# A change to a kernel

A Trainium2 kernel in raw Bass. Each change is traced through the code before it is run; then its result is given, and at the end why.

## The inputs

From the reference program:

~~~python
D_MODEL = 1024
BATCH = 1
SEQ = 256
DEPTH = 2
GRID_W = 64
CTX_LEN = 256
N_MIXERS = 2
N_A_LAYERS = (DEPTH + 1) // 2
N_B_LAYERS = DEPTH // 2
D_FF = 2816
N_MOD = 9
EPS = 1e-6
ROPE_BASE = 10000.0
Q_BLOCK = 128
NEG_INF = -1e30
A_HEADS = 8
A_HEAD_DIM = 64
A_V_DIM = 2 * A_HEAD_DIM
A_QKV_COLS = 3 * A_HEADS * A_V_DIM
A_WIDTH = A_HEADS * A_V_DIM
B_Q_HEADS = 16
B_KV_HEADS = 4
B_HEAD_DIM = 64
B_GROUP = B_Q_HEADS // B_KV_HEADS
B_QKV_COLS = (B_Q_HEADS + 2 * B_KV_HEADS) * B_HEAD_DIM
B_WIDTH = B_Q_HEADS * B_HEAD_DIM
WINDOW = 128
BAND_BLOCK = 128
HEAD_DIM = 64
NORM_EPS = 1e-6
RWKV_HEADS = 8
RWKV_WIDTH = RWKV_HEADS * HEAD_DIM
RWKV_DECAY_RANK = 64
RWKV_ICLR_RANK = 64
RWKV_GATE_RANK = 128
RWKV_GN_EPS = 64e-5
NSA_Q_HEADS = 8
NSA_KV_GROUPS = 2
NSA_CMP_LEN = 32
NSA_CMP_STRIDE = 16
NSA_CMP_HIDDEN = 256
NSA_SEL_BLOCK = 64
NSA_SEL_TOPN = 16
NSA_WINDOW = 512
NSA_FORCE_SCORE = 1e9
SWA_Q_HEADS = 8
SWA_KV_HEADS = 2
SWA_WINDOW = 128
REL_BUCKETS = 32
PEER_HEADS = 8
def setup_inputs(seed=0):
    out = dict(first_inputs(seed))
    for name, value in second_inputs(seed + 1).items():
        if name != "x":
            out[name + "_2"] = value
    return out
def setup_inputs(seed=0):
    import zlib
    import numpy as np
    out = dict(_drawn_inputs(seed))
    spreads = {}
    factors = {'b_q_gain': 6.371,
     'b_k_gain': 6.087,
     'b_sink': 8.0,
     'ln2_w_2': 3.203,
     'lnf_w_2': 2.844,
     'rwkv_k_k_2': 4.841,
     'rwkv_ln_w_2': 4.67,
     'rwkv_ln_b_2': 4.17,
     'nsa_pe_k_2': 7.796,
     'swa_sinks_2': 7.122}
    for name, (base, spread) in spreads.items():
        noise = np.random.default_rng([zlib.crc32(name.encode()), seed]).standard_normal(out[name].shape)
        drawn = base * np.exp(spread * noise) if base else spread * noise
        out[name] = __import__('jax').numpy.asarray(drawn.astype(out[name].dtype))
    for name, factor in factors.items():
        out[name] = (out[name] * factor).astype(out[name].dtype)
    return out
~~~

## The kernel

This version passes the check below. Parts that the changes do not touch are left out, as marked.

~~~python
import math
from contextlib import ExitStack
import numpy as np
import concourse.bass as bass
from concourse import mybir
P = 128
F32 = mybir.dt.float32
F32R = mybir.dt.float32r
U32 = mybir.dt.uint32
I32 = mybir.dt.int32
ALU = mybir.AluOpType
ACT = mybir.ActivationFunctionType
AX = mybir.AxisListType.X
D = 1024
DC = D // P
LAT, CTX = 256, 256
TOK = LAT + CTX
# ... lines 18 to 24 left out
A_HEADS = 8
# ... lines 26 to 30 left out
CH = 64
# ... lines 32 to 38 left out
W_TILE = 16
W_SLOTS = 3
GROUP = W_TILE // 2
SPLITS = 4
HALF = FC // 2
HALF_GROUPS = HALF * (2 * DC + DC) // GROUP
GATED_GROUPS = 2 * HALF * DC // GROUP
ABREAST = 4
assert GROUP == DC
# ... lines 48 to 54 stand in the diff
PARTNERS = [32 * b + 16 * a + i for a in range(2) for b in range(2) for i in range(16)]
B_COLS = [D, D + P, *range(0, D, P)]
B_ORDER = [8 * (c // 4) + 4 * x + c % 4 for c in range(8) for x in range(2)]
N_ORDER = [4 * x + u for u in range(4) for x in range(2)]
def by_head(order, a, axis, width=HD):
# ... lines 60 to 62 left out
def weight_plan():
    plan = []
    def add(name, layer, row, col, width=1):
        if len(plan) % W_TILE + width > W_TILE:
            while len(plan) % W_TILE:
                plan.append(None)
        plan.append((name, layer, row, col, width))
        plan.extend(["+"] * (width - 1))
    def align():
        while len(plan) % W_TILE:
            plan.append(None)
    def ffn(which, layer):
        align()
        for part in range(0, FC, HALF):
            if part == 0:
                columns = ABREAST_OF(which, layer)
                for k in range(DC):
                    for half, j in columns:
                        add(f"ffn_{which}_wi", layer, k * P, half * FF + j * P)
                    while len(plan) % GROUP:
# ... lines 83 to 86 left out
            for j in range(part or ABREAST, part + HALF):
# ... lines 88 to 90 left out
            for m in range(DC):
                for f in range(part, part + HALF):
# ... lines 93 to 103 left out
    for half in range(2):
# ... lines 105 to 117 left out
    square("b_w_o", 0, range(0, D, P), abreast=4)
    ffn("post", 1)
    align()
# ... lines 121 to 128 stand in the diff
        for name in ("nsa_ck", "nsa_cv"):
            for k in range(16):
                add(name + "_w1", l, k * P, 0, 2)
        square("nsa_ck_w2", l, [0], 2 * P)
        square("nsa_cv_w2", l, [0], 2 * P)
        for k in range(DC):
            add("w_in", l, k * P, IN["nvw"], 2)
        square("w_in", l, range(IN["sq"], IN["sv"], P))
        square("w_in", l, [IN["sv"]])
        square("w_in", l, range(IN["gates"], IN["gates"] + D, P))
        align()
        for m in range(DC):
            for i, name in enumerate(("w_br_a", "w_br_b", "w_br_c")):
                if i:
                    square("w_in", l, [IN["gates"] + i * D + m * P])
# ... lines 144 to 152 left out
    while len(plan) % W_TILE:
        plan.append(None)
    return plan
PLAN = weight_plan()
ASIDE = {PLAN.index((*first, width)) // W_TILE + i: at + i
         for l in range(2) for first, width, at, n in ((("nsa_ck_w1", l, 0, 0), 2, 0, 3), (("peer_wq", l, 0, 0), 1, 3, 6))
         for i in range(n)}
IN_RING = [n for n in range(len(PLAN) // W_TILE) if n not in ASIDE]
NTH = {n: i for i, n in enumerate(IN_RING)}
# ... lines 162 to 240 left out
class Signal:
    def __init__(self, sem, unit=1):
        self.sem, self.unit, self.seen = sem, unit, {}
    def due(self, eng, n=1):
        self.seen[id(eng)] = self.seen.get(id(eng), 0) + n
        return self.unit * self.seen[id(eng)]
class Ring:
    def __init__(self, full, free, bufs):
        self.full, self.free, self.bufs = full, free, bufs
        self.claimed, self.taken = 0, 0
    def given_back(self, n=1):
        return max(self.claimed + n - len(self.bufs), 0)
# ... lines 253 to 256 left out
    def claim(self):
        self.claimed += 1
        return self.bufs[(self.claimed - 1) % len(self.bufs)]
# ... lines 260 to 262 left out
def model_kernel(nc, wstream, adastream, adafirst, cond, cond_cols, vecs, consts, onehots, tokens, peer_uv, out):
    ctx = ExitStack()
    with ctx:
        def sem(name):
            return ctx.enter_context(nc.semaphore(name))
        def sb(name, shape, dt=F32):
            return ctx.enter_context(nc.sbuf_tensor(name, shape, dt))
        def signal(name, unit=1):
# ... lines 271 to 276 stand in the diff
        ada_t = sb("ada_t", [P, 2, D])
        cst = sb("cst", [P, N_CONST])
        vec = sb("vec", [P, N_VEC])
# ... lines 280 to 284 left out
        with ExitStack() as split:
            def part(name, *shape):
                return split.enter_context(nc.sbuf_tensor(name, [P, *shape], F32R))
            h_hi, h_lo = part("h_hi", DC, TOK), part("h_lo", DC, TOK)
            w_hi, w_lo = part("w_hi", SPLITS, GROUP * P), part("w_lo", SPLITS, GROUP * P)
            hid_hi, hid_lo = part("hid_hi", HALF, TOK), part("hid_lo", HALF, TOK)
        with ExitStack() as split:
            part("under_bias", 16 * 3 * P)
            merged_hi = part("merged_hi", DC, LAT)
            part("under_w", 2 * SPLITS * GROUP * P)
# ... lines 295 to 300 stand in the diff
            at, width = CONST_AT[name]
            w = w or width
            return cst[:, at + i * w:at + (i + 1) * w]
        def v(name, i=0, w=1):
            at = VEC_AT[name][0] + i
            return vec[:, at:at + w]
        ident, ones, bones = const("ident"), const("ones"), const("bones")
        eps = const("eps")
        class Carve:
            def __init__(self, at=0):
                self.at = at
            def __call__(self, *shape):
                n = int(np.prod(shape))
                a = arena[:, self.at:self.at + n]
# ... lines 315 to 329 left out
        w_full = [sem(f"w_full{i}") for i in range(W_SLOTS)]
        aside_full = [sem(f"aside_full{i}") for i in range(9)]
        aside = [arena[:, ARENA - (i + 1) * W_TILE * P:ARENA - i * W_TILE * P] for i in range(3)]
# ... lines 333 to 342 left out
        xn_ready = signal("xn_ready")
# ... lines 344 to 346 left out
        h_ready = signal("h_ready")
        hid_ready = signal("hid_ready")
        act_chain, dve_chain, pool_chain = sem("act_chain"), sem("dve_chain"), sem("pool_chain")
        D_ = ring("psd", [ps[:, i, :] for i in range(4)])
        A_ = ring("psa", [ps[:, 4 + i, :] for i in range(4)])
        phases = {}
        def end_phase(eng):
            n = phases[id(eng)] = phases.get(id(eng), 0) + 1
            eng.drain().then_inc(phase_done, 1)
            eng.wait_ge(phase_done, 4 * n)
        class Stepper:
# ... lines 358 to 365 left out
            def reached(self, n):
                self.eng.wait_ge(self.chain, n)
        IN_ROWS = (3, 4, 5)
        class Weights:
            def __init__(self, pe):
                self.pe, self.at, self.owed, self.tile, self.used = pe, 0, 0, None, 0
            def next(self, *key, width=1):
                while PLAN[self.at] in (None, "+"):
                    self.at += 1
                assert PLAN[self.at] == (*key, width), (PLAN[self.at], key, width)
                tile, b = divmod(self.at, W_TILE)
                if self.tile != tile:
                    self.wait_for(*key, width=width)
                    if self.tile is not None and self.tile not in ASIDE:
                        self.owed += 1
                    if ASIDE.get(self.tile) in IN_ROWS:
                        self.used += 1
                    self.tile = tile
                self.at += 1
                return self.standing(*key, width=width)
            def standing(self, *key, width=1):
                tile, b = divmod(PLAN.index((*key, width)), W_TILE)
                if tile in ASIDE:
                    return aside[ASIDE[tile]][:, b * P:(b + width) * P]
                return wt[:, NTH[tile] % W_SLOTS, b * P:(b + width) * P]
            def wait_for(self, *key, width=1):
                tile = PLAN.index((*key, width)) // W_TILE
                if tile in ASIDE:
                    self.pe.wait_ge(aside_full[ASIDE[tile]], 16 * (key[1] + 1))
                else:
                    self.pe.wait_ge(w_full[NTH[tile] % W_SLOTS], 16 * (NTH[tile] // W_SLOTS + 1))
            def go_to(self, *key, width=1):
                self.at = PLAN.index((*key, width))
            def go_on_behind(self, *key, owed, width=1):
                self.go_to(*key, width=width)
                self.tile, self.owed = self.at // W_TILE, owed
# ... lines 402 to 408 left out
            def mm(o, lhsT, rhs, start=True, stop=True, inc=None, **kw):
                ins = pe.matmul(o, lhsT, rhs, start=start, stop=stop, **kw)
                if inc is not None:
                    ins.then_inc(inc, 1)
                elif W.used and not start:
                    ins.then_inc(aside_used, 1)
                    W.used -= 1
                elif W.owed and not start:
                    ins.then_inc(w_free, 1)
                    W.owed -= 1
                return ins
            return mm
        def pe_project(pe, W, mm, name, l, cols, T, ring_of, src, parts_ready=False):
            for n, c in enumerate(cols):
                r = ring_of(n)
                pe.wait_ge(r.free, r.given_back())
# ... lines 425 to 431 stand in the diff
            pe.wait_ge(A_.free, A_.given_back())
            bank = A_.claim()
            for k in range(DC):
# ... lines 435 to 451 left out
        def dve_scaled(dve, step, k, T, l, which):
            for r in range(T // LAT):
                seg = slice(r * LAT, (r + 1) * LAT)
                step(dve.tensor_scalar(hT[:, k, seg], xT[:, k, seg], mod[:, l, (3 * which + 1) * DC + k, r:r + 1], None,
                                       ALU.mult))
        def pe_parts(pe, mm, T, idle=0, square=square_of, summed=SUMMED):
# ... lines 458 to 487 left out
        def dve_normed_chunk(dve, dst, k, seg, gain):
            return dve.scalar_tensor_tensor(out=dst, in0=xT[:, k, seg], scalar=gain, in1=rstd[:, seg],
                                            op0=ALU.mult, op1=ALU.mult)
# ... lines 491 to 497 stand in the diff
                ins = act.activation(seg, seg, ACT.Identity, bias=mod[:, l, 3 * which * DC + k, r:r + 1],
                                     scale=mod[:, l, (3 * which + 1) * DC + k, r:r + 1])
            return ins
        def dve_residual(dve, step, m, l, which, T, last, nxt=None, square=square_of, summed=SUMMED):
            dve.wait_ge(D_.full, D_.filled())
            bank = D_.take()
            for r in range(T // LAT):
                seg = xT[:, m, r * LAT:(r + 1) * LAT]
                ins = dve.scalar_tensor_tensor(out=seg, in0=bank[:, r * LAT:(r + 1) * LAT],
                                               scalar=mod[:, l, (3 * which + 2) * DC + m, r:r + 1], in1=seg,
# ... lines 508 to 519 left out
        SPLIT_END = 2 * DC * TOK + 2 * SPLITS * GROUP * P
# ... lines 521 to 532 left out
        h_hi_ready = signal("h_hi_ready")
        raw_ready = signal("raw_ready")
        def groups_of(name, layer, cols, col=0):
            first = PLAN.index((name, layer, 0, col, 1))
            assert first % W_TILE == 0
            return range(first // GROUP, first // GROUP + cols // P * DC // GROUP)
        def raw_group(g):
            return wt[:, NTH[g // 2] % W_SLOTS, (g % 2) * GROUP * P:(g % 2 + 1) * GROUP * P]
        class SplitHi:
# ... lines 542 to 545 left out
            def ahead(self):
                if self.left:
                    g = self.left.pop(0)
                    n = NTH[g // 2]
                    self.act.wait_ge(w_full[n % W_SLOTS], 16 * (n // W_SLOTS + 1))
                    self.act.wait_ge(split_ring.free, split_ring.given_back())
                    hi, _ = split_ring.claim()
                    self.act.activation(hi, raw_group(g), ACT.Copy).then_inc(w_hi_ready.sem, 1)
        split_done = [0]
        class SplitLo:
# ... lines 556 to 559 left out
            def ahead(self):
                if self.left:
                    g = self.left.pop(0)
                    self.dve.wait_ge(w_hi_ready.sem, w_hi_ready.due(self.dve))
                    hi, lo = split_ring.bufs[split_done[0] % SPLITS]
# ... lines 565 to 572 left out
        class SplitWeights:
            def __init__(self, pe, W):
                self.pe, self.W, self.group, self.owed = pe, W, None, 0
            def next(self, *key, width=1):
                W = self.W
                while PLAN[W.at] in (None, "+"):
                    W.at += 1
                assert PLAN[W.at] == (*key, width), (PLAN[W.at], key)
                group, b = divmod(W.at, GROUP)
                if self.group != group:
                    self.pe.wait_ge(split_ring.full, split_ring.filled())
                    self.bufs = split_ring.take()
                    if self.group is not None:
                        self.owed += 1
                    self.group = group
                W.at += 1
                return [w[:, b * P:(b + width) * P] for w in self.bufs]
            def mm(self, o, pairs, start, stop, inc):
                for i, (a, b) in enumerate(pairs):
                    ins = self.pe.matmul(o, a, b, start=start and i == 0, stop=stop and i == len(pairs) - 1)
                if inc is not None:
                    ins.then_inc(inc, 1)
                elif self.owed and not start:
                    ins.then_inc(split_ring.free, 1)
                    self.owed -= 1
# ... lines 598 to 607 left out
        def pe_by_chunk(pe, SW, columns, T, key, before=lambda k: None, amid=lambda k: None, behind=lambda k: None, early=lambda: None):
            def high(k, c, bank):
                hi, lo = SW.next(*key(k, c))
                SW.mm(bank[:, 0:T], ((hi, h_hi[:, k, 0:T]), (lo, h_hi[:, k, 0:T])), k == 0, False, None)
                return hi
            for k in range(DC - 1):
                before(k)
                pe.wait_ge(h_hi_ready.sem, h_hi_ready.due(pe))
# ... lines 616 to 620 left out
                pe.wait_ge(h_ready.sem, h_ready.due(pe))
# ... lines 622 to 626 left out
            pe.wait_ge(h_hi_ready.sem, h_hi_ready.due(pe))
            for i in range(0, len(columns), 2):
                ws = [high(k, c, bank) for c, _, bank in columns[i:i + 2]]
                if i == 0:
                    pe.wait_ge(h_ready.sem, h_ready.due(pe))
# ... lines 632 to 669 left out
        def dve_low(dve, k, T):
            dve.wait_ge(h_hi_ready.sem, h_hi_ready.due(dve))
            dve.tensor_tensor(h_lo[:, k, 0:T], hT[:, k, 0:T], h_hi[:, k, 0:T].bitcast(F32),
                              ALU.subtract).then_inc(h_ready.sem, 1)
        def dve_xn(dve, k, T):
            dve.tensor_tensor(hT[:, k, 0:T], xT[:, k, 0:T], rstd[:, 0:T], ALU.mult).then_inc(xn_ready.sem, 1)
# ... lines 676 to 739 left out
        def act_first_norm(act, step, groups, T):
# ... lines 741 to 743 left out
            def tokens(k):
                act.wait_ge(xn_ready.sem, xn_ready.due(act))
                act.wait_ge(mod_set, k + 1)
                step(modulate(act, 0, 0, T, k))
                act.activation(h_hi[:, k, 0:T], hT[:, k, 0:T], ACT.Copy).then_inc(h_hi_ready.sem, 1)
# ... lines 749 to 761 left out
        def act_split_norm(act, groups, l, sub, T, abreast=False):
            weights = SplitHi(act, groups, BEGUN, BEGUN)
            for k in range(DC):
                act.wait_ge(xn_ready.sem, xn_ready.due(act))
                for r in range(T // LAT):
                    seg = slice(r * LAT, (r + 1) * LAT)
                    ins = act.activation(h_hi[:, k, seg], hT[:, k, seg], ACT.Identity,
                                         bias=mod[:, l, 3 * sub * DC + k, r:r + 1])
                ins.then_inc(h_hi_ready.sem, 1)
# ... lines 771 to 773 left out
        def dve_split_norm(dve, step, groups, l, sub, T, abreast=False):
            weights = SplitLo(dve, step, groups, BEGUN, BEGUN)
            dve.wait_ge(rstd_ready.sem, rstd_ready.due(dve))
            for k in range(DC + 2):
                if k < DC:
                    if k == DC - 1:
                        dve_scaled(dve, step, k, T, l, sub)
                    dve.tensor_tensor(hT[:, k, 0:T], hT[:, k, 0:T], rstd[:, 0:T], ALU.mult).then_inc(xn_ready.sem, 1)
                if k >= 2:
                    j = k - 2
                    dve.wait_ge(h_hi_ready.sem, h_hi_ready.due(dve))
                    for r in range(T // LAT):
                        seg = slice(r * LAT, (r + 1) * LAT)
# ... lines 787 to 789 left out
                    ins.then_inc(h_ready.sem, 1)
# ... lines 791 to 799 left out
        def pe_ffn(pe, W, mm, which, l, T, idle=0, first=False):
            SW = SplitWeights(pe, W)
# ... lines 802 to 841 left out
        def act_ffn(act, step, which, l, sub, T, following, first=False):
# ... lines 843 to 854 left out
            def hidden(j):
                act.wait_ge(raw_ready.sem, raw_ready.due(act))
                act.activation(hid_hi[:, j, 0:T], hid_raw[:, 0:T], ACT.Copy).then_inc(hid_hi_ready.sem, 1)
# ... lines 858 to 876 left out
        def dve_ffn(dve, step, which, l, sub, T, following, ada=(), nxt=None, first=False):
# ... lines 878 to 881 left out
            def raw():
# ... lines 883 to 926 left out
        def pool_swapped(pool, n):
            for i in range(n):
                pool.wait_ge(qn_ready.sem, qn_ready.due(pool))
                qn, turned = qn_bufs[i % 2], swap_bufs[i % 2]
                for a in range(4):
                    src, dst = (slice(32 * b, 32 * b + 32) for b in (a, a ^ 1))
                    pool.dma_start(turned[dst, :], qn[src, :]).then_inc(swapped[i % 2].sem, 16)
        def act_squared(act, step, T):
# ... lines 935 to 938 left out
            raw, sq = raw_ring.claim(), sqh_ring.claim()
            act.activation(raw[:, 0:T], bank[:, 0:T], ACT.Copy).then_inc(raw_ring.full, 1)
# ... lines 941 to 952 left out
        def dve_normed(dve, step, i, out_, gain, T):
            dve.wait_ge(raw_ring.full, raw_ring.filled())
            dve.wait_ge(rs_ring.full, rs_ring.filled())
            raw, r, qn = raw_ring.take(), rs_ring.take(), qn_bufs[i % 2]
# ... lines 957 to 965 left out
        def dve_turned(dve, step, i, out_):
            dve.wait_ge(swapped[i % 2].sem, swapped[i % 2].due(dve))
            o, turned = out_[:, 0:LAT], swap_bufs[i % 2]
# ... lines 969 to 972 left out
        def pe_a_qkv(pe, W, mm):
            SW = SplitWeights(pe, W)
# ... lines 975 to 1060 left out
        A_UNITS = [(h, q) for q in range(4) for h in range(A_HEADS)]
        LAG = 3
        U = Carve()
        a_probs = [U(2, TOK) for _ in range(3)]
        a_mixed = [U(TOK) for _ in range(3)]
        turned = [U(4, P) for _ in range(4)]
# ... lines 1067 to 1077 left out
        SA, SB, SN = Attention("a"), Attention("b"), Attention("n")
        def keys_of(q):
            return (0, TOK) if q < QT else (LAT, TOK)
        def pe_a_attend(pe, W, mm):
            n = len(A_UNITS)
            for i in range(n + LAG + 1):
                if i < n:
                    h, q = A_UNITS[i]
                    k0, k1 = keys_of(q)
                    if i >= 2:
                        pe.wait_ge(SA.raised, i - 1)
# ... lines 1089 to 1093 left out
                if LAG <= i < n + LAG:
# ... lines 1095 to 1097 left out
                    pe.wait_ge(SA.even, u + 1)
                    for j in range((k1 - k0) // P):
                        ins = pe.transpose(t[:, j * P:(j + 1) * P], a[:, j * P:(j + 1) * P], ident)
                    ins.then_inc(SA.turned, 1)
                if i > LAG:
# ... lines 1103 to 1106 left out
                    pe.wait_ge(SA.kept, u + 1)
                    if u >= 2:
                        pe.wait_ge(SA.stored, u - 1)
# ... lines 1110 to 1115 left out
            pe.wait_ge(SA.stored, n)
# ... lines 1117 to 1128 left out
        def act_a_attend(act, step):
            n = len(A_UNITS)
            for i in range(n + LAG):
                if i >= LAG:
# ... lines 1133 to 1135 left out
                    act.wait_ge(SA.turned, u + 1)
                    act.activation(turned[u % 4][:, 0:w // P, :],
                                   turn_banks[u % 2][:, 0:w].rearrange("p (a b) -> p a b", b=P),
                                   ACT.Copy).then_inc(SA.kept, 1)
                if i < n:
                    k0, k1 = keys_of(A_UNITS[i][1])
                    w = k1 - k0
                    act.wait_ge(SA.peaked, i + 1)
# ... lines 1144 to 1146 left out
                    ins.then_inc(SA.raised, 1)
                if n <= i < n + 2:
                    h = i - n
                    act.wait_ge(SA.stored, A_UNITS.index((h, 3)) + 1)
                    act_head_square(act, step, h)
        def dve_a_attend(dve, step):
            n = len(A_UNITS)
            for i in range(n + LAG + 2):
                if i < n:
                    k0, k1 = keys_of(A_UNITS[i][1])
                    dve.wait_ge(SA.scored, i + 1)
                    dve.tensor_reduce(nmax[:, i % 8, :], a_banks[i % 2][:, :, 0:k1 - k0], AX, ALU.max,
                                      negate=True).then_inc(SA.peaked, 1)
                if 1 <= i < n + 1:
                    u = i - 1
                    rs = rsum[:, u % 8, :]
                    dve.wait_ge(SA.raised, u + 1)
                    dve.reciprocal(rs, rs).then_inc(a_inverse, 1)
                if i >= LAG + 2:
                    x = i - LAG - 2
                    h, q = A_UNITS[x]
                    dve.wait_ge(SA.valued, x + 1)
                    dve.tensor_copy(oT[:, h, q * P:(q + 1) * P], value_banks[x % 2][:, 0:P]).then_inc(SA.stored, 1)
                if 2 <= i < n + 2:
# ... lines 1171 to 1175 left out
                    dve.scalar_tensor_tensor(out=a[:, 0:w], in0=p[:, 0, 0:w], scalar=rs[:, 0:1], in1=p[:, 1, 0:w],
                                             op0=ALU.mult, op1=ALU.add).then_inc(SA.even, 1)
# ... lines 1178 to 1184 left out
        def pe_a_out(pe, W, mm):
            SW = SplitWeights(pe, W)
# ... lines 1187 to 1189 left out
        def act_a_out(act, step):
            weights = SplitHi(act, with_next(groups_of("a_w_o", 0, D), ffn_groups("post", 0)), ahead=1)
            for h in range(A_HEADS + 1):
# ... lines 1193 to 1202 left out
                if h >= 1:
                    act.wait_ge(raw_ready.sem, raw_ready.due(act))
                    act.activation(h_hi[:, h - 1, :], oT[:, h - 1, :], ACT.Copy).then_inc(h_hi_ready.sem, 1)
# ... lines 1206 to 1213 left out
        def dve_a_out(dve, step):
            weights = SplitLo(dve, step, with_next(groups_of("a_w_o", 0, D), ffn_groups("post", 0)), ahead=1)
            for h in range(A_HEADS + 1):
# ... lines 1217 to 1223 left out
                if h >= 1:
                    dve.wait_ge(h_hi_ready.sem, h_hi_ready.due(dve))
                    dve.tensor_tensor(h_lo[:, h - 1, :], oT[:, h - 1, :], h_hi[:, h - 1, :].bitcast(F32),
                                      ALU.subtract).then_inc(h_ready.sem, 1)
# ... lines 1228 to 1251 left out
        def pe_b_qkv(pe, W, mm):
            SW = SplitWeights(pe, W)
# ... lines 1254 to 1300 left out
        def pe_b_attend(pe, W, mm):
            n = len(B_PAIRS)
            for i in range(n + LAG + 1):
# ... lines 1304 to 1311 left out
                if LAG <= i < n + LAG:
# ... lines 1313 to 1321 left out
                    ins.then_inc(SB.turned, 1)
# ... lines 1323 to 1333 left out
        def act_b_attend(act):
            n = len(B_PAIRS)
            for i in range(n + LAG):
                if i >= LAG:
                    u = i - LAG
                    act.wait_ge(SB.turned, u + 1)
                    act.activation(b_turned[u % 3], ps[:, 4:6].rearrange("p x (a b) -> p x a b", b=P),
                                   ACT.Copy).then_inc(SB.kept, 1)
                if i < n:
                    sv = sinkv[:, i % 8]
                    act.wait_ge(SB.peaked, i + 1)
# ... lines 1345 to 1348 left out
        def dve_b_attend(dve, step):
            step(dve.tensor_scalar(sink_neg, v("b_sink", 0, B_HEADS), -1.0, None, ALU.mult))
            n = len(B_PAIRS)
            for i in range(n + LAG + 2):
                if i < n:
                    u, q = B_PAIRS[i]
                    sv, sink = sinkv[:, i % 8], sink_neg[:, 2 * u:2 * u + 2]
                    dve.wait_ge(SB.scored, i + 1)
# ... lines 1357 to 1361 left out
                if i >= LAG + 2:
                    x = i - LAG - 2
                    ux, qx = B_PAIRS[x]
                    dve.wait_ge(SB.valued, x + 1)
                    dve.tensor_copy(oB[:, ux, qx * P:(qx + 1) * P], value_banks[x % 2][:, 0:P]).then_inc(SB.stored, 1)
                if i < n:
                    step.reached(top)
                    step.reached(step.mark(dve.tensor_tensor(sv[:, 0, :], sv[:, 0, :], sink, ALU.min)))
                    dve.tensor_tensor(sv[:, 2, :], sv[:, 0, :], sink, ALU.subtract).then_inc(SB.peaked, 1)
# ... lines 1371 to 1380 left out
        def pool_b_attend(pool):
            for w in range(len(B_PAIRS)):
                pool.wait_ge(b_inverse, w + 1)
                if w >= 3:
                    pool.wait_ge(SB.turned, w - 2)
# ... lines 1386 to 1388 left out
        B0 = 16 * 3 * P
# ... lines 1390 to 1421 left out
            bank = D_.take()
            dve.tensor_copy(dst, bank[:, 0:w]).then_inc(D_.free, 1)
        def slot(n, k=1):
# ... lines 1425 to 1431 stand in the diff
        pprev, iclr, gate, kk, bonus, sqk, kmod = fm(8), fm(9), fm(10), fm(11), fm(12), fm(13), fm(14)
        rt, kt, at_, bt = pcum, pinv, pprev, iclr
        vtok, atok, btok, ktok = (slot(n).rearrange("p (t f) -> p t f", t=2) for n in (15, 11, 0, 1))
# ... lines 1435 to 1441 left out
        ROWS = [slice(i * CH, (i + 1) * CH) for i in range(2)]
# ... lines 1443 to 1454 left out
        to_act = signal("to_act")
        to_dve = signal("to_dve")
        def by_group(tok, t):
# ... lines 1458 to 1464 stand in the diff
                        pe.wait_ge(A_.free, A_.given_back())
                        mm(A_.claim()[:, 0:LAT], w[r, m * P:(m + 1) * P], zs[r, z, :]).then_inc(A_.full, 1)
# ... lines 1467 to 1476 stand in the diff
            for m in range(RC):
                pe.wait_ge(A_.free, A_.given_back())
                mm(A_.claim()[:, 0:LAT], bones, sqk[:, m]).then_inc(A_.full, 1)
            for n in (3, 8, 9, 10, 11):
                project(n)
# ... lines 1482 to 1487 left out
            pe.wait_ge(A_.free, A_.claimed)
            nsa_bank[l, 0] = A_.bufs[(A_.claimed + 3) % 4]
# ... lines 1490 to 1512 stand in the diff
            for m in range(RC):
                act.wait_ge(A_.full, A_.filled())
                bank = A_.take()
# ... lines 1516 to 1531 stand in the diff
                    step(dve.tensor_copy(raw[:, 1:], bank[:, 0:LAT]))
                    dve.sem_inc(D_.free, 1)
                    z = zs[:, n, :]
# ... lines 1535 to 1540 stand in the diff
            for m in range(RC):
                step(dve.tensor_scalar(kk[:, m], zk[:, m], v("k_k", l * RC + m), None, ALU.mult))
            step(dve.tensor_tensor(sqk, kk, kk, ALU.mult))
# ... lines 1544 to 1549 left out
            step(dve.tensor_tensor(pprev, lcum, ld, ALU.subtract))
# ... lines 1551 to 1580 left out
        class NsaColumns:
# ... lines 1582 to 1596 left out
            def project(self, steps):
                for _ in range(steps):
                    if self.done % DC == 0:
                        self.pe.wait_ge(N_.free, N_.given_back())
                        self.bank = N_.claim()
                    self.step(self.bank)
# ... lines 1603 to 1609 left out
        def pe_rwkv_core(pe, W, mm, l):
# ... lines 1611 to 1653 left out
            def first(t):
# ... lines 1655 to 1723 left out
        def act_rwkv_core(act, step, l):
            def tokens(dst):
                for t in range(2):
                    act.wait_ge(A_.full, A_.filled())
                    bank = A_.take()
                    act.activation(dst[:, t], bank, ACT.Copy).then_inc(A_.free, 1)
# ... lines 1730 to 1743 left out
            def nsa_query(n):
                act.wait_ge(N_.full, l * len(NSA_COLS) + n + 1)
                act.activation(fN[:, n, :], nsa_bank[l, n][:, 0:LAT], ACT.Copy, scale=SCALE).then_inc(N_.free, 1)
# ... lines 1747 to 1770 left out
            for t in range(2):
                for c in range(2):
                    act.wait_ge(A_.full, A_.filled())
                    bank = A_.take()
                    act.activation(xat[:, :, t, c * CH:(c + 1) * CH],
                                   bank[:, 0:4 * CH].rearrange("p (u j) -> p u j", j=CH), ACT.Copy).then_inc(A_.free, 1)
# ... lines 1777 to 1841 left out
        def pe_rwkv_out(pe, W, mm, l):
            project = nsa_columns[l].project
# ... lines 1844 to 2041 left out
        def act_nsa_in(act, step, l):
# ... lines 2043 to 2058 left out
            for t in range(2):
                act.wait_ge(K_.full, K_.filled())
                act.activation(vsw[:, t, 0, :], K_.take()[:, 0:P], ACT.Copy).then_inc(K_.free, 1)
# ... lines 2062 to 2178 left out
        def pe_rel(pe, W, mm, l):
# ... lines 2180 to 2184 left out
            place = [0, None]
# ... lines 2186 to 2350 left out
        def pe_merge(pe, W, mm, l):
            SW = SplitWeights(pe, W)
# ... lines 2353 to 2382 left out
            for m in range(2, DC):
                if m == DC - 1:
                    pe.wait_ge(A_.free, A_.given_back())
                    first = A_.claim()
# ... lines 2387 to 2438 left out
        def act_merge(act, step, l):
# ... lines 2440 to 2444 left out
            for n in range(N_MERGE + 1):
# ... lines 2446 to 2457 left out
                if n and n % 3 == 0:
                    m = n // 3 - 1
                    act.wait_ge(raw_ready.sem, raw_ready.due(act))
                    act.activation(merged_hi[:, m], merged[:, m], ACT.Copy).then_inc(h_hi_ready.sem, 1)
            def scaled(k, seg):
                act.wait_ge(res_ready.sem, res_ready.due(act))
                act.activation(hT[:, k, seg], xT[:, k, seg], ACT.Copy,
                               scale=v("ln2", l * DC + k)).then_inc(h_ready.sem, 1)
# ... lines 2466 to 2495 left out
        def dve_merge(dve, step, l):
            weights = SplitLo(dve, step, merge_groups(l), ahead=1)
            for n, (whole, hi, lo) in enumerate(TO_SPLIT):
                dve.wait_ge(h_hi_ready.sem, h_hi_ready.due(dve))
                ins = dve.tensor_tensor(lo, whole, hi.bitcast(F32), ALU.subtract)
                if whole is TO_SPLIT[-1][0]:
                    step(ins)
                    dve.sem_inc(h_ready.sem, 1)
                else:
                    ins.then_inc(h_ready.sem, 1)
                for _ in range(GROUPS_BEHIND.get(n, 0)):
                    weights.ahead()
            for n in range(N_MERGE + 1):
# ... lines 2509 to 2511 left out
                if n and n % 3 == 0:
                    m = n // 3 - 1
                    dve.wait_ge(h_hi_ready.sem, h_hi_ready.due(dve))
                    dve.tensor_tensor(merged_lo[:, m], merged[:, m], merged_hi[:, m].bitcast(F32),
                                      ALU.subtract).then_inc(h_ready.sem, 1)
# ... lines 2517 to 2619 left out
        def act_peer_squares(act, t):
            for half in range(2):
                seg = slice(4 * half, 4 * half + 4), slice(t * P, (t + 1) * P)
                act.wait_ge(res_ready.sem, res_ready.due(act))
                act.activation(hT[:, seg[0], seg[1]], xT[:, seg[0], seg[1]], ACT.Square).then_inc(part_ready.sem, 1)
        def act_peer_root(act, step, t):
            seg = slice(t * P, (t + 1) * P)
# ... lines 2627 to 2629 left out
        def dve_first_tile(dve, l, k):
            seg = slice(0, P)
# ... lines 2632 to 2635 left out
            else:
                dve_normed_chunk(dve, ztok[:, 0, k * P:(k + 1) * P], k, seg, v("lnf", k)).then_inc(first_out, 1)
        def dve_last_norm(dve):
            seg = slice(P, LAT)
# ... lines 2640 to 2713 left out
        def act_peer(act, step, l):
# ... lines 2715 to 2730 left out
            for i, (t, h) in enumerate(HEADS):
# ... lines 2732 to 2737 left out
                for s in range(h * PEER_K, (h + 1) * PEER_K):
# ... lines 2739 to 2746 left out
                    act.activation(diag[n % DIAGS], ident, ACT.Copy, scale=a[:, 1:2]).then_inc(diag_ready.sem, 1)
# ... lines 2748 to 2795 left out
        def dve_numbers(dve, step, t, h, first, n, width, known=0):
# ... lines 2797 to 2852 left out
        def dve_peer_out(dve, step, t, done, l=None):
            for half, bank in enumerate(y_banks(t)):
# ... lines 2855 to 2858 left out
                seg = xT[:, 4 * half:4 * half + 4, t * P:(t + 1) * P]
# ... lines 2860 to 2897 left out
        def _(pe):
            W = Weights(pe)
            mm = make_mm(pe, W)
            def b_out():
                pe_bias(pe, mm)
                SW = SplitWeights(pe, W)
# ... lines 2904 to 2940 left out
        def _(act):
            step = Stepper(act, act_chain)
            def b_out():
                weights = SplitHi(act, with_next(groups_of("b_w_o", 0, D), ffn_groups("post", 1)), ahead=1)
                for k in range(DC):
                    act.activation(h_hi[:, k, 0:LAT], oB[:, k, :], ACT.Copy).then_inc(h_hi_ready.sem, 1)
# ... lines 2947 to 2989 left out
        def _(dve):
            step = Stepper(dve, dve_chain)
            def b_out():
                dve_bias(dve, step)
                weights = SplitLo(dve, step, with_next(groups_of("b_w_o", 0, D), ffn_groups("post", 1)), ahead=1)
                for k in range(DC):
                    dve.wait_ge(h_hi_ready.sem, h_hi_ready.due(dve))
                    dve.tensor_tensor(h_lo[:, k, 0:LAT], oB[:, k, :], h_hi[:, k, 0:LAT].bitcast(F32),
                                      ALU.subtract).then_inc(h_ready.sem, 1)
# ... lines 2999 to 3032 left out
        def _(pool):
# ... lines 3034 to 3036 left out
            for n in range(N_STAGES):
# ... lines 3038 to 3048 left out
                    pool_store_bias(pool)
                if n == 9:
                    pool_copy_bias(pool)
# ... lines 3052 to 3057 stand in the diff
                    pool_ada(pool, ADA_POST0)
                if n == 5:
                    pool_ada(pool, ADA_PRE1)
# ... lines 3061 to 3066 left out
        def _(sp):
            sp.dma_start(cst[:, 0:N_FIRST], consts[:, 0:N_FIRST]).then_inc(ones_loaded, 16)
            sp.dma_start(mini[:, 4 * P:6 * P], cond_cols).then_inc(cols_loaded, 16)
            for i in range(2):
                half = slice(i * DC // 2, (i + 1) * DC // 2)
                sp.dma_start(xT[:, half, :], tokens[:, half, :]).then_inc(tok_loaded[i], 16)
            sp.dma_start(vec[:, :], vecs).then_inc(vec_loaded, 16)
            merge_at = [NTH[PLAN.index(("w_br_a", l, 0, 0, 1)) // W_TILE] for l in range(2)]
            out_at = [NTH[PLAN.index(("w_out", l, 0, 0, 1)) // W_TILE] for l in range(2)]
            layer_at = PLAN.index(("peer_subkeys", 0, 0, (2 * PEER_H - 1) * P, 1)) // W_TILE + 1
            for n in range(W_TILES):
                for i in STRIPS_BEFORE.get(n, ()):
# ... lines 3079 to 3083 left out
                if n == W_SLOTS:
# ... lines 3085 to 3087 left out
                for l in range(2):
                    if NTH[n] == NTH[PLAN.index(("w_in", l, 0, IN["nq"], 1)) // W_TILE] + W_SLOTS:
# ... lines 3090 to 3097 left out
                if NTH[n] >= W_SLOTS:
                    sp.wait_ge(w_free, NTH[n] - W_SLOTS + 1)
                slot = NTH[n] % W_SLOTS
                sp.dma_start(wt[:, slot, :], wstream[n]).then_inc(w_full[slot], 16)
# ... lines 3102 to 3115 left out
def pack(inputs):
# ... lines 3117 to 3154 left out
    w_in = arrays["w_in"].copy()
    for at, width in ((IN["nq"], HD), (IN["ngate"], 3), (IN["sq"], HD)):
# ... lines 3157 to 3176 left out
    first = by_row[:, :, :2].transpose(3, 1, 0, 2, 4).reshape(DC, P, DC * 2 * P)
# ... lines 3178 to 3201 left out
~~~

## The check

Each version is built for the chip and then run in the instruction-level simulator with its race detector on. The run must end, and the outputs must be finite and agree with the reference within bounds. A version can fail by a data race, a semaphore race, a deadlock, NaN or inf, wrong values, a read of memory that it has not written, or a refusal by the build. The simulator fills memory that was never written with NaN and refuses most reads of bytes that still belong to an earlier tile.

## Change 1, to the kernel above

~~~diff
--- before.py
+++ after.py
@@ -48,7 +48,9 @@
 IN = dict(rw=0, nq=1792, nkc=2304, nvc=2432, nks=2560, nvs=2688, nkw=2816, nvw=2944, ngate=3072,
           sq=3096, sk=3608, sv=3736, gates=3864)
 MIX_ORDER = (12, 13, 4, 5, 6, 7, 0, 1, 2, 3, 8, 9, 10, 11)
-AFTER_MIX = {6: "rwkv_wa", 0: "rwkv_g2"}
+AFTER_MIX = {7: ("rwkv_wa", "rwkv_g2")}
+PLAIN_MIX = 2
+DVE_LOWS = ()
 def ABREAST_OF(which, layer):
     columns = [(half, j) for j in range(ABREAST) for half in range(2)]
     return columns[:-1] if (which, layer) == ("pre", 0) else columns
@@ -121,8 +123,8 @@
     for l in range(2):
         for n in MIX_ORDER:
             square("w_in", l, [n * P])
-            if n in AFTER_MIX:
-                add(AFTER_MIX[n], l, 0, 0, 4)
+            for name in AFTER_MIX.get(n, ()):
+                add(name, l, 0, 0, 4)
         square("w_in", l, [*range(IN["nq"], IN["nvs"], P), IN["nkw"]])
         square("w_in", l, [IN["nvs"]])
         align()
@@ -271,6 +273,9 @@
             return Signal(sem(name), unit)
         def ring(name, bufs):
             return Ring(sem(name + "_full"), sem(name + "_free"), bufs)
+        with ExitStack() as split:
+            x_rounded, h_rounded = (split.enter_context(nc.sbuf_tensor(name, [P, DC, TOK], F32R))
+                                    for name in ("x_rounded", "h_rounded"))
         xT = sb("xT", [P, DC, TOK])
         hT = sb("hT", [P, DC, TOK])
         wt = sb("wt", [P, W_SLOTS, W_TILE * P])
@@ -295,6 +300,9 @@
             z_hi, z_lo = part("z_hi", DC, LAT), part("z_lo", DC, LAT)
             o_hi, o_lo = part("o_hi", 3 * RC, LAT), part("o_lo", 3 * RC, LAT)
             merged_lo = part("merged_lo", DC, LAT)
+        with ExitStack() as split:
+            part("under_in", 16 * 3 * P + 16 * 1024)
+            in_w = part("in_w", 3, 2, GROUP * P)
         arena = sb("arena", [P, ARENA])
         ps = ctx.enter_context(nc.psum_tensor("ps", [P, 8, 512], F32))
         def const(name, i=0, w=None):
@@ -425,7 +433,7 @@
                 bank = r.claim()
                 for k in range(DC):
                     if parts_ready and n == 0:
-                        pe.wait_ge(h_ready.sem, h_ready.due(pe))
+                        pe.wait_ge(xn_ready.sem, (DENSE_NORMS + l) * DC + k + 1)
                     mm(bank[:, 0:T], W.next(name, l, k * P, c), src[:, k, 0:T], k == 0, k == DC - 1,
                        r.full if k == DC - 1 else None)
         def pe_norm(pe, mm, T):
@@ -491,7 +499,7 @@
         def dve_norm(dve, seg, gain, first):
             dve.wait_ge(rstd_ready.sem, rstd_ready.due(dve))
             for k in range(DC):
-                dve_normed_chunk(dve, hT[:, k, seg], k, seg, v(gain, first + k)).then_inc(h_ready.sem, 1)
+                dve_normed_chunk(dve, hT[:, k, seg], k, seg, v(gain, first + k)).then_inc(xn_ready.sem, 1)
         def modulate(act, l, which, T, k):
             for r in range(T // LAT):
                 seg = hT[:, k, r * LAT:(r + 1) * LAT]
@@ -1425,7 +1433,33 @@
             return arena[:, B0 + n * 1024:B0 + (n + k) * 1024]
         def fm(n):
             return slot(n).rearrange("p (m t) -> p m t", t=LAT)
-        zraw = arena[:, B0 + 15 * 1024:B0 + 15 * 1024 + 4 * (LAT + 1)].rearrange("p (m t) -> p m t", t=LAT + 1)
+        zraw = arena[:, B0 + 15 * 1024:B0 + 15 * 1024 + 2 * (LAT + 1)].rearrange("p (m t) -> p m t", t=LAT + 1)
+        n_hi, n_lo = x_rounded[:, :, LAT:TOK], h_rounded[:, :, LAT:TOK]
+        in_bufs = [[in_w[:, i, half] for half in range(2)] for i in range(3)]
+        in_raised, in_free, in_split = SA.peaked, SA.turned, (SA.valued, SA.scored)
+        in_from = len(A_UNITS)
+        SPLIT_MIX = MIX_ORDER[PLAIN_MIX:]
+        DENSE_NORMS = 6
+        def in_count(l, j):
+            return l * len(SPLIT_MIX) + j
+        def in_lows(l, j, by_dve):
+            return in_from + sum((i in DVE_LOWS) == by_dve for i in range(len(SPLIT_MIX))) * l + sum(
+                (i in DVE_LOWS) == by_dve for i in range(j + 1))
+        def in_raw(l, j):
+            return raw_group(PLAN.index(("w_in", l, 0, SPLIT_MIX[j] * P, 1)) // GROUP)
+        def act_in_high(act, l, *js):
+            for j in js:
+                n = in_count(l, j)
+                tile = NTH[PLAN.index(("w_in", l, 0, SPLIT_MIX[j] * P, 1)) // W_TILE]
+                act.wait_ge(w_full[tile % W_SLOTS], 16 * (tile // W_SLOTS + 1))
+                if n >= 3:
+                    act.wait_ge(in_free, in_from + n - 2)
+                act.activation(in_bufs[n % 3][0], in_raw(l, j), ACT.Copy).then_inc(in_raised, 1)
+        def low_part(eng, l, j):
+            n = in_count(l, j)
+            hi, lo = in_bufs[n % 3]
+            eng.wait_ge(in_raised, in_from + n + 1)
+            eng.tensor_tensor(lo, in_raw(l, j), hi.bitcast(F32), ALU.subtract).then_inc(in_split[j in DVE_LOWS], 1)
         zs = arena[:, B0 + 4096:B0 + 4096 + 14 * LAT].rearrange("p (m t) -> p m t", t=LAT)
         zr, zk, zv = zs[:, 0:4], zs[:, 4:8], zs[:, 8:12]
         ld, lcum, pcum, pinv = fm(0), fm(1), fm(2), fm(3)
@@ -1458,7 +1492,27 @@
             return tok[:, t].rearrange("p (u g f) -> p u g f", g=2, f=HD)
         def pe_rwkv_in(pe, W, mm, l):
             def project(n):
-                pe_project(pe, W, mm, "w_in", l, [n * P], LAT, lambda _: D_, hT, parts_ready=n == MIX_ORDER[0])
+                if n not in SPLIT_MIX:
+                    pe_project(pe, W, mm, "w_in", l, [n * P], LAT, lambda _: D_, hT, parts_ready=n == MIX_ORDER[0])
+                    return
+                j = SPLIT_MIX.index(n)
+                c = in_count(l, j)
+                if j == 0:
+                    h_hi_ready.due(pe, 2)
+                    pe.wait_ge(h_ready.sem, h_ready.due(pe, 2))
+                pe.wait_ge(in_split[j in DVE_LOWS], in_lows(l, j, j in DVE_LOWS))
+                pe.wait_ge(D_.free, D_.given_back())
+                bank = D_.claim()
+                hi, lo = in_bufs[c % 3]
+                for k in range(DC):
+                    W.next("w_in", l, k * P, n * P)
+                    f = slice(k * P, (k + 1) * P)
+                    pe.matmul(bank[:, 0:LAT], hi[:, f], n_hi[:, k], start=k == 0, stop=False)
+                    ins = pe.matmul(bank[:, 0:LAT], hi[:, f], n_lo[:, k], start=False, stop=False)
+                    if k == 0 and c:
+                        ins.then_inc(in_free, 1)
+                    ins = pe.matmul(bank[:, 0:LAT], lo[:, f], n_hi[:, k], start=False, stop=k == DC - 1)
+                ins.then_inc(D_.full, 1)
             def lora(w, z, parts):
                 for m in range(RC):
                     for r in parts:
@@ -1467,10 +1521,13 @@
             for n in (12, 13, 4, 5, 6):
                 project(n)
             pe.wait_ge(act_ready.sem, act_ready.due(pe))
-            lora(W.next("rwkv_wa", l, 0, 0, width=4), 12, ROWS)
-            for n in (7, 0):
-                project(n)
-            lora(W.next("rwkv_g2", l, 0, 0, width=4), 13, [slice(0, P)])
+            W.wait_for("rwkv_wa", l, 0, 0, width=4)
+            lora(W.standing("rwkv_wa", l, 0, 0, width=4), 12, ROWS)
+            project(7)
+            W.next("rwkv_wa", l, 0, 0, width=4)
+            gates_up = W.next("rwkv_g2", l, 0, 0, width=4)
+            project(0)
+            lora(gates_up, 13, [slice(0, P)])
             for n in (1, 2):
                 project(n)
             pe.wait_ge(mix_ready.sem, mix_ready.due(pe))
@@ -1490,23 +1547,32 @@
             nsa_columns[l] = NsaColumns(pe, W, mm, l)
             nsa_columns[l].early(DC)
         def act_rwkv_in(act, step, l):
+            for half in range(2):
+                act.wait_ge(xn_ready.sem, xn_ready.due(act, DC // 2))
+                ks = slice(half * DC // 2, (half + 1) * DC // 2)
+                act.activation(n_hi[:, ks], hT[:, ks, 0:LAT], ACT.Copy).then_inc(h_hi_ready.sem, 1)
+            act_in_high(act, l, 0, 1, 2)
             act.wait_ge(to_act.sem, to_act.due(act))
             step(act.activation(zs[0:64, 12, :], zs[0:64, 12, :], ACT.Tanh))
             step(act.activation(zs[:, 13, :], zs[:, 13, :], ACT.Sigmoid))
             act.sem_inc(act_ready.sem, 1)
+            act_in_high(act, l, 3, 4)
             for m in range(RC):
                 for dst, bias in ((ld, "w0"), (iclr, "a0")):
                     act.wait_ge(A_.full, A_.filled())
                     bank = A_.take()
                     act.activation(dst[:, m], bank[:, 0:LAT], ACT.Sigmoid, bias=v(bias, l * RC + m)).then_inc(A_.free, 1)
+            act_in_high(act, l, 5, 6, 7)
             for m in range(RC):
                 act.wait_ge(A_.full, A_.filled())
                 bank = A_.take()
                 act.activation(gate[:, m], bank[:, 0:LAT], ACT.Copy).then_inc(A_.free, 1)
             act.drain().then_inc(to_dve.sem, 1)
             load_ln_exp(act)
+            act_in_high(act, l, 8)
             act.wait_ge(to_act.sem, to_act.due(act))
             act.activation(pprev, pprev, ACT.Exp)
+            act_in_high(act, l, 9)
             act.activation(pcum, lcum, ACT.Exp)
             step(act.activation(pinv, lcum, ACT.Exp, scale=-1.0))
             act.sem_inc(to_dve.sem, 1)
@@ -1516,16 +1582,20 @@
                 step(act.activation(lcum[:, m], bank[:, 0:LAT], ACT.Copy))
                 act.sem_inc(A_.free, 1)
             act.sem_inc(to_dve.sem, 1)
+            act_in_high(act, l, 10, 11)
             act.wait_ge(to_act.sem, to_act.due(act))
             act_rsqrt(act, step, lcum, lcum, 1.0, 0.0)
             act.sem_inc(to_dve.sem, 1)
+        def pool_rwkv_in(pool, l):
+            for j in [j for j in range(len(SPLIT_MIX)) if j not in DVE_LOWS]:
+                low_part(pool, l, j)
         def dve_rwkv_in(dve, step, l):
             dve_norm(dve, slice(P if l else 0, LAT), "ln1", l * DC)
             step(dve.memset(zraw[:, :, 0:1], 0.0))
             place = [0]
             def mix(*cols):
                 for n in cols:
-                    raw = zraw[:, place[0] % 4]
+                    raw = zraw[:, place[0] % 2]
                     place[0] += 1
                     dve.wait_ge(D_.full, D_.filled())
                     bank = D_.take()
@@ -1535,6 +1605,11 @@
                     step(dve.tensor_tensor(z, raw[:, 0:LAT], raw[:, 1:], ALU.subtract))
                     step(dve.scalar_tensor_tensor(out=z, in0=z, scalar=v("mu", l * 14 + n), in1=raw[:, 1:],
                                                   op0=ALU.mult, op1=ALU.add))
+            for half in range(2):
+                ks = slice(half * DC // 2, (half + 1) * DC // 2)
+                dve.wait_ge(h_hi_ready.sem, h_hi_ready.due(dve))
+                dve.tensor_tensor(n_lo[:, ks], hT[:, ks, 0:LAT], n_hi[:, ks].bitcast(F32), ALU.subtract
+                                  ).then_inc(h_ready.sem, 1)
             mix(12, 13)
             dve.sem_inc(to_act.sem, 1)
             mix(4, 5, 6, 7)
@@ -3052,6 +3127,7 @@
                 for l in range(2):
                     if n == 10 + l * 8:
                         pool_load_bias(pool, l)
+                        pool_rwkv_in(pool, l)
                 if n == 0:
                     pool_ada(pool, ADA_PRE0)
                 if n == 4:
~~~

### Trace

1. The hunks, in order.
 - Constants: `AFTER_MIX` now places both low-rank matrices behind column 7. `PLAIN_MIX = 2` and `DVE_LOWS = ()` are new.
 - `weight_plan`: two names of width 4 go behind column 7, so the tile layout of `wt` changes.
 - `x_rounded` and `h_rounded`: F32R views under `xT` and `hT`.
 - `in_w`: 3*2*1024 elements, placed 16*3*P + 16*1024 = 22528 elements into the arena.
 - `pe_project` and `dve_norm`: the signal moves from `h_ready` to `xn_ready`.
 - `zraw`: two rows instead of four. New `n_hi`, `n_lo`, `in_bufs`; the reused semaphores `SA.peaked`, `SA.turned`, `SA.valued`, `SA.scored`; `act_in_high` and `low_part`.
 - `pe_rwkv_in`: raw `pe.matmul` products for twelve columns, and a reordered low-rank part.
 - `act_rwkv_in`, `pool_rwkv_in` and `dve_rwkv_in`: producers of the high and low parts. The pool stage list calls the new pool routine.

2. Plan layout. `SPLIT_MIX` = (4,5,6,7,0,1,2,3,8,9,10,11). Each column is `square(... [n * P])`, the eight k blocks of one group. The `align()` after `ffn("post", 1)` puts layer 0 at a tile boundary. Call that tile's ring number T.
 - T: 12, 13.
 - T+1: 4, 5.
 - T+2: 6, 7.
 - T+3: `rwkv_wa` (4 blocks), `rwkv_g2` (4 blocks), 0.
 - T+4: 1, 2.
 - T+5: 3, 8.
 - T+6: 9, 10.
 - T+7: 11 and then `nq`.
 Each split column starts at a multiple of `GROUP`, so `raw_group` takes exactly its eight blocks. `ASIDE` starts at `nsa_ck_w1` and `peer_wq`, so these tiles are all in the ring.

3. Views. `n_hi` is columns 256..511 of `x_rounded`, `n_lo` the same of `h_rounded`. The norm reads columns 0..255 of `xT` and writes columns of `hT` below 256. The halves are disjoint. Whether left-out lines use the upper halves in this stage is not visible. The scoped tensors have the shape and element size of `xT` and `hT`, and those are allocated next, so the addresses coincide if scoped release works as it does for `h_hi` under the arena. `in_w` begins at B0 + 16*1024 with B0 = 6144. `zraw` ends at B0 + 15*1024 + 514, below it. The old four rows would have ended at 15*1024 + 1028, four elements inside `in_w`; two rows close that.

4. Reused counters. After A attention each of the four semaphores stands at 32, since `A_UNITS` has 4*8 entries. For c = 0 the ACT copy raises `SA.peaked` to 33. Pool waits for `in_from + n + 1` = 33, subtracts, and raises `SA.valued` to 33. PE waits for `in_lows(0, 0, False)` = 32 + 0 + 1 = 33. These agree. For n = 3 ACT needs `SA.turned` >= 33. PE increments it at k == 0 of c = 1, after all products of c = 0, and the Trainium skill states that matmuls complete in program order, so buffer 0 is free. For n = 11 the need is 41, met by c = 9. The buffer counts close.

5. Input parts. ACT takes `xn_ready` in two steps of four and raises `h_hi_ready` twice. DVE takes one each time and raises `h_ready` twice. PE consumes two of each at j == 0. The counts match. Pool subtracts from SBUF operands only, so its ban on PSUM does not apply.

6. Do the weight slots still turn over? SP loads ring tile N only after `sp.wait_ge(w_free, NTH[n] - W_SLOTS + 1)`. Tile T+3 therefore needs `w_free` >= T+1, which means tiles 0..T have all been handed back. `w_free` is raised for ring weights by `make_mm`: `elif W.owed and not start: ins.then_inc(w_free, 1)`. `W.next` merely adds to `owed`.

7. PE by hand in layer 0, ring numbers as in step 2.
 - `project(12)`: not in `SPLIT_MIX`, so `pe_project` with `mm`. Seven non-start products pay any debt for tiles before T. At most T releases can stand here, because T+1 would let SP overwrite tile T while 12 and 13 are read.
 - `project(13)`: same tile, `owed` stays 0.
 - `project(4)`: the first `W.next` enters T+1, `self.owed += 1` gives 1. The products are `pe.matmul(bank...)` directly. The only increments are `in_free` (skipped for c = 0) and `D_.full`. `owed` stays 1.
 - `project(5)`: same tile, `owed` 1, increments `in_free` and `D_.full`.
 - `project(6)`: enters T+2, `owed` becomes 2, still no `w_free`.
 - Then the `act_ready` wait, and `W.wait_for("rwkv_wa", l, 0, 0, width=4)`, a wait for the load of T+3.

8. Can another line hand tile T back in time? `act_in_high` raises only `in_raised`, `low_part` only `in_split`. `lora` follows the wait, and its `mm` calls use the default `start=True`, so they never reach the `w_free` branch. `SplitWeights.mm` raises `split_ring.free` and is not called here. The split rings belong to FFN, attention and merge groups; an extra release from them for T would be premature by step 7, since nothing orders it behind columns 12 and 13. The two debts therefore remain unpaid.

9. The cycle. SP stands at `sp.wait_ge(w_free, T + 1)` with T releases. PE stands at `wait_for("rwkv_wa")`, waiting for SP's load of T+3. PE's next non-start `mm` lies beyond that wait. ACT also stops: `act_in_high(act, l, 3, 4)` includes j = 4, column 0, whose `w_full` wait is again for T+3. Before the change, column 4 went through `pe_project`, whose second product paid for tile T. No schedule can escape this, because it depends only on PE program order and the counters.

10. Could PE stop or fail earlier? T+1 and T+2 need T-1 and T releases, present once column 12 has run. ACT's j = 0..2 have tiles T+1 and T+2 and three empty buffers. `to_act` comes after `mix(12, 13)`, fed by the two plain columns, so `act_ready` can arrive. The plain column's waits `(DENSE_NORMS + l) * DC + k + 1` rest on six earlier norms of eight counts; the left-out stages decide that count. A low constant would permit an early read, a high one would also stop PE. Whether `in_w` meets the aside tiles at the arena end depends on `ARENA`, also left out. Neither is shown to be a fault.

11. Weighing. The high and low buffers, their counters and the views close on the printed lines. The missing `w_free` increment in the raw products is certain, and it bites in the first trip of layer 0, before any output. The forecast is a hang: PE and ACT wait for tile T+3, SP waits for the release of tile T.

Verdict before the run: it deadlocks (chance of passing: 4 in 100).

### Result

The version deadlocked.

~~~text
DeadlockException: Deadlock detected!
simulate(): machine quiescent with 14 timeline(s) still parked — deadlock:
  Core 0: PE waits for SP, SP waits for PE.
  Core 0: PE is stuck at I-9705 (EventSemaphore, just before kernel.py:418): w_full0 (Sem115) is 864 and must be >= 880. SP I-43164 (DMACopy, kernel.py:3177) would add 16, but SP is stuck at it; 27 more instructions would add to it.
  Core 0: SP is stuck at I-43164 (DMACopy, kernel.py:3177): w_free (Sem128) is 159 and must be >= 160. PE I-9986 (Matmult, kernel.py:418) would add 1, but comes 249 inst
~~~

## Trying a fix

Steps 6 to 9 of the trace found this. With T = 159, `w_full0` at 864 instead of 880 is the missing load of ring tile 162, and SP's `w_free` at 159 instead of 160 is tile T's unpaid release. The split products must pay `W.owed`.

~~~diff
--- before.py
+++ after.py
@@ -1512,6 +1512,5 @@
                     if k == 0 and c:
                         ins.then_inc(in_free, 1)
-                    ins = pe.matmul(bank[:, 0:LAT], lo[:, f], n_hi[:, k], start=False, stop=k == DC - 1)
-                ins.then_inc(D_.full, 1)
+                    mm(bank[:, 0:LAT], lo[:, f], n_hi[:, k], False, k == DC - 1, D_.full if k == DC - 1 else None)
             def lora(w, z, parts):
                 for m in range(RC):
~~~

The low product now goes through `mm`, so column 4 releases T, column 6 T+1, column 0 T+2, and later columns the rest. ACT and Pool have finished reading a tile by then, because PE waited on `in_split` for each of its split columns. `D_.full` stays on the last product and `in_free` on a separate one. The main remaining risk is a fault hidden behind the hang: the `DENSE_NORMS` count, arena overlap, or left-out users of the upper halves. Chance of passing: 77 in 100.

The patched version passed the check.

The run confirms that paying through `mm` ends the hang and that no second fault hid behind it in this check; the patched version was not run on a chip. The patch cures the fault. It gives up none of the change: high and low parts, buffers and `in_free` stay. By the printed lines the `n_lo` product could pay instead, through `mm` for k >= 1, where it carries no increment (not run).

## Why change 1 failed

Entering a tile through `W.next` only records a debt, and among the printed lines only `mm` pays `W.owed`, on a product that is not a start and carries no increment of its own. The rule comes from the code. Before the change these columns went through `pe_project`, so every column brought `mm` products that could pay. A chip has the same semaphore cycle and would hang (not run).

The trace in hindsight. Steps 6 to 9 decided it.
Step 7 is false in "Seven non-start products pay any debt": k = 7 carries `D_.full` and takes the first branch, so six products (k = 1 to 6) can pay.
The deadlock's counts settle the doubt in step 10 about an earlier stop in this stage of layer 0. The `xn_ready` constant, the use of the upper halves and the aside tiles against `in_w` rest on left-out lines; the patched version keeps all of them and passed the check.

To carry over. When products move from a helper such as `mm` to bare `pe.matmul`, list every increment the helper attaches besides its explicit one, and count the ring's releases up to the next wait for a tile that reuses the slot.
